# A change to a kernel

A Trainium2 kernel in Tile for eight cores. Each change is traced through the code before it is run; then its result is given, and at the end why.

## The inputs

From the reference program:

~~~python
D_MODEL = 1024
BATCH = 1
SEQ = 512
DEPTH = 2
GRID_W = 64
CTX_LEN = 256
ROPE_THETA = 10000.0
NORM_EPS = 1e-6
SUBLN_EPS = 1e-5
LN_EPS = 1e-5
Q_BLOCK = 128
A_GROUPS = 8
A_WIDTH = D_MODEL // 2
A_GROUP_DIM = A_WIDTH // A_GROUPS
A_CHUNK = 128
B_HEADS = 4
B_HEAD_DIM = 64
B_V_DIM = 2 * B_HEAD_DIM
B_WIDTH = B_HEADS * B_V_DIM
B_QK = B_HEADS * 2 * B_HEAD_DIM
EVEN_IN = 3 * A_WIDTH + 2 * B_QK + 2 * B_WIDTH
EVEN_MIX = A_WIDTH + B_WIDTH
EVEN_SPLITS = (A_WIDTH, 2 * A_WIDTH, 3 * A_WIDTH, 3 * A_WIDTH + B_QK,
               3 * A_WIDTH + 2 * B_QK, 3 * A_WIDTH + 2 * B_QK + B_WIDTH)
C_HEADS = 8
C_NOPE = 128
C_ROPE = 64
C_V = 128
C_Q_RANK = 256
C_KV_RANK = 128
C_WIDTH = C_HEADS * C_V
ODD_IN = C_Q_RANK + C_KV_RANK + C_ROPE + C_WIDTH
ODD_SPLITS = (C_Q_RANK, C_Q_RANK + C_KV_RANK, C_Q_RANK + C_KV_RANK + C_ROPE)
N_EVEN = (DEPTH + 1) // 2
N_ODD = DEPTH // 2
kernel_name = 'hybrid_gmlp_diffattn_mla_prefix_dit'
F32 = jnp.float32
~~~

The reference program's inputs, by name, type and shape, before any split over the cores:

~~~text
x: bfloat16 [1, 512, 1024]
c: bfloat16 [1, 1024]
ctx: bfloat16 [1, 256, 1024]
c_ctx: bfloat16 [1024]
norm_w: bfloat16 [2, 1024]
ada_w: bfloat16 [2, 1024, 3072]
ada_b: bfloat16 [2, 3072]
even_w_in: bfloat16 [1, 1024, 3584]
a_ws: bfloat16 [1, 8, 128, 128]
a_bs: bfloat16 [1, 8, 128]
a_ln_w: bfloat16 [1, 512]
a_ln_b: bfloat16 [1, 512]
b_lq1: bfloat16 [1, 64]
b_lk1: bfloat16 [1, 64]
b_lq2: bfloat16 [1, 64]
b_lk2: bfloat16 [1, 64]
b_subln_w: bfloat16 [1, 128]
even_w_out: bfloat16 [1, 1024, 1024]
odd_w_in: bfloat16 [1, 1024, 1472]
c_q_norm_w: bfloat16 [1, 256]
c_wq_b: bfloat16 [1, 256, 1536]
c_kv_norm_w: bfloat16 [1, 128]
c_wkv_b: bfloat16 [1, 128, 2048]
odd_w_out: bfloat16 [1, 1024, 1024]
final_w: bfloat16 [1024]
~~~

## The kernel

This version passes the check below. Parts that the changes do not touch are left out, as marked.

~~~python
import math
import numpy as np
import concourse.bass as bass
from concourse import mybir
from concourse.libnrt import PhysicalAddress, get_dma_mask_from_physical, logical_to_physical_core_id
BF = mybir.dt.bfloat16
FH = mybir.dt.float16
F32 = mybir.dt.float32
ACT = mybir.ActivationFunctionType
OP = mybir.AluOpType
AX = mybir.AxisListType
GROUPS = [list(range(8))]
CORES = ("core_a", "core_b", "hbm")
PAIRS = ("core_a", "core_b")
P = 128
LAM_INIT = 0.8 - 0.6 * math.exp(-0.3 * 0)
# ... lines 17 to 27 left out
def _tables():
    dim, gw = 64, 64
    half = dim // 2
# ... lines 31 to 48 left out
    for hf in range(2):
# ... lines 50 to 59 left out
        for hf in range(2):
# ... lines 61 to 73 left out
    sel[0, :64] = 1.0
    sel[1, 64:] = 1.0
# ... lines 76 to 83 stand in the diff
    nc = tc.nc
    hp_np, kr_np, mat_np = _tables()
    c_half = nc.inline_tensor(hp_np, name="c_half")
    c_kr = nc.inline_tensor(kr_np, name="c_kr")
    c_mat = nc.inline_tensor(mat_np, name="c_mat")
    pid = nc.sync.partition_id()
    half = pid % 2
    hb = pid // 2
    E = mybir.EngineType
    def after(dma, inst):
        tc.add_manual_dep(dma.ins, inst.ins.name,
                          mybir.DependencyInfo(mybir.DependencyClass.Sync, mybir.DependencyReason.DATA),
                          reason="paced load")
    from contextlib import ExitStack
    with ExitStack() as st:
        sb = st.enter_context(tc.sbuf_pool(name="sb", bufs=1))
        wk = st.enter_context(tc.sbuf_pool(name="wk", bufs=2))
        pbig = st.enter_context(tc.psum_pool(name="pbig", bufs=2))
        pacc = st.enter_context(tc.psum_pool(name="pacc", bufs=2))
        ptr = st.enter_context(tc.psum_pool(name="ptr", bufs=1))
# ... lines 104 to 107 left out
        def acc(name, shape=(P, 512), dt=F32):
            return pacc.tile(list(shape), dt, name=name, tag="acc")
        turn = [0]
        def trp(name, shape, dt=F32):
            n = int(np.prod(shape[1:])) * mybir.dt.size(dt)
            turn[0] ^= 1
            if turn[0] or n > 1536:
                turn[0] = 1
                return ptr.tile(list(shape), dt, name=name, tag="tr")
            return pts.tile(list(shape), dt, name=name, tag="ts")
        dz = sb.tile([P, P], BF, name="dz")
        def warm(n, out):
            for _ in range(n):
                nc.tensor.matmul(out, dz[:], dz[:], start=True, stop=True)
        def tile(name, shape, dt=F32, tag=None):
            return sb.tile(list(shape), dt, name=name, tag=tag or name)
# ... lines 124 to 136 stand in the diff
        A.dma_start(out=rowsA[0:16, :], in_=ins["norm_w"].rearrange("l (b c) -> (l b) c", c=P))
        A.dma_start(out=rowsA[16:22, :], in_=ins["ada_b"].rearrange("l (b c) -> (l b) c", c=P))
# ... lines 139 to 146 stand in the diff
        W = {}
# ... lines 148 to 162 stand in the diff
        G.memset(ones[:], 1.0)
        hones = tile("hones", [P, P], BF)
# ... lines 165 to 167 left out
        one1 = tile("one1", [1, P])
# ... lines 169 to 171 left out
        sel2 = cm2[0:2, 0:P]
        idb = tile("idb", [P, P], BF)
        G.tensor_copy(idb[:], idh)
        idf = tile("idf", [P, P])
        G.tensor_copy(idf[:], idh)
        def rsqrt_ms(out, ss, n, eps):
# ... lines 178 to 183 stand in the diff
        A.activation(out=cth[:], in_=condf[:], func=ACT.Tanh, scale=0.5)
# ... lines 185 to 225 stand in the diff
        xA = big("xA", (P, 2, 8, P), FH)
        xB = acc("xB", (P, 8, P), FH)
# ... lines 228 to 234 stand in the diff
                A.activation(out=junk[:], in_=xt[:, t, :], func=ACT.Square, accum_out=ss0[:, t:t + 1])
        def x_h(t):
            xh[t] = wk.tile([P, 1024], FH, name="xh", tag="xh", bufs=3)
            V.tensor_scalar(out=xh[t][:], in0=xt[:, t, :], scalar1=r0[:, t:t + 1], scalar2=None, op0=OP.mult)
# ... lines 239 to 264 stand in the diff
                               in1=vcA[:, 0:8].unsqueeze(2).to_broadcast([P, 8, 2]), op0=OP.add, op1=OP.mult)
        xm = tile("xm", [P, 8, 384], FH)
        kT = [tile("kT0", [P, 384], FH), tile("kT1", [P, 384], FH)]
        qT = tile("qT", [P, 384], FH)
        dk = acc("dk", (P, P))
# ... lines 270 to 276 stand in the diff
            for k in range(8):
                mm(ps, W[seg][:, k, :], xm[:, k, :], start=(k == 0), stop=(k == 7))
        def rope_rest(seg, ps, dst):
            pre = wk.tile([P, 256], FH, name="pre", tag="pre")
            A.copy(pre[:], ps[:, 0:256])
            A.copy(dst[:, 256:384], ps[:, 256:384])
            t1 = wk.tile([P, 256], F32, name="t1", tag="t1")
            V.tensor_tensor(out=t1[:], in0=ps[:, 0:256], in1=cosF, op=OP.mult)
            pr = acc("pr_" + seg, (P, 256))
# ... lines 286 to 293 stand in the diff
        gv = tile("gv", [P, 3, P])
        st_ = tile("st_", [P, 2, 3])
        ps = acc("ps_av", (P, 3, P))
        for t in range(3):
            for k in range(8):
                mm(ps[:, t, :], xm[:, k, t * P:(t + 1) * P], W["av"][:, k, :], start=(k == 0), stop=(k == 7))
        for t in range(3):
# ... lines 301 to 334 stand in the diff
        for f in range(2):
            nc.sync.dma_start(out=xown[48 * f:48 * f + 32, :], in_=xo_l[bass.ds(pid, 1), f, :, :].rearrange("s j d -> (s j) d"))
            nc.sync.dma_start(out=xown[48 * f + 32:48 * f + 48, :], in_=xo_c[bass.ds(pid, 1), f, :, :].rearrange("s j d -> (s j) d"))
        ckr = tile("ckr", [P, 2, 96])
# ... lines 339 to 345 stand in the diff
        sendA = tile("sendA", [P, 8, 48], BF)
        recA = tile("recA", [P, 8, 48], BF)
        recB = tile("recB", [P, 8, 48], BF)
        ev1 = tile("ev1", [P, 8, 3, 2])
        def send_cols(buf, t):
            return buf[:, 4 * t:4 * t + 4, 0:32] if t < 2 else buf[:, :, 32:48]
# ... lines 352 to 384 stand in the diff
            V.reciprocal(rc[:], sm[t][:])
            D = wk.tile([P, 2, P], BF, name="D", tag="D")
            V.tensor_scalar(out=D[:, 0, :], in0=idb[:], scalar1=rc[:, 0:1], scalar2=None, op0=OP.mult)
            V.tensor_scalar(out=D[:, 1, :], in0=idb[:], scalar1=rc[:, 1:2], scalar2=nlam[:], op0=OP.mult, op1=OP.mult)
            D0[t] = D
        pTs = {}
        def at_tr(t):
            pTs[t] = wk.tile([P, 2, 3, P], BF, name="pT", tag="pT")
            hn = 3 if t < 2 else 1
            for hf in range(2):
# ... lines 395 to 405 stand in the diff
            for hf in range(2):
# ... lines 407 to 419 stand in the diff
            nc.tensor.transpose(op_[:], on[:], idh)
            return V.scalar_tensor_tensor(out=send_cols(sendB, t), in0=tok_cols(op_[:], t), scalar=wsub[:],
                                          in1=tok_cols(zg[:, t * P:(t + 1) * P], t), op0=OP.mult, op1=OP.mult)
        def pair_send(cc, sem, dst, src):
            for arm in tc.SwitchCoreId([E.Pool], n=256):
                rank = arm.logical % 8
# ... lines 426 to 466 stand in the diff
        V.tensor_scalar(out=mom[:].rearrange("p a b -> p (a b)"), in0=ssum[:], scalar1=1.0 / 512, scalar2=None, op0=OP.mult)
        var = tile("var", [P, 3])
        V.tensor_tensor(out=var[:], in0=mom[:, 0, :], in1=mom[:, 0, :], op=OP.mult)
        V.tensor_tensor(out=var[:], in0=mom[:, 1, :], in1=var[:], op=OP.subtract)
# ... lines 471 to 550 stand in the diff
        w1v = ins["odd_w_in"][0].rearrange("(k p) c -> p k c", p=P)
        nc.sync.dma_start(out=W1[:], in_=w1v[:, :, 0:448])
        wkv = tile("wkv", [P, 256], BF)
        nc.sync.dma_start(out=wkv[:], in_=ins["c_wkv_b"][0])
        wq = tile("wq", [P, 2, 192], BF)
# ... lines 556 to 559 left out
        m1 = ev1[:].rearrange("p r j c -> p (r j) c")
# ... lines 561 to 568 stand in the diff
        for b in range(8):
# ... lines 570 to 575 stand in the diff
        ms = pts.tile([P, 96], F32, name="ms", tag="ts")
        for q in range(4):
# ... lines 578 to 602 stand in the diff
                            in1=rs[:].unsqueeze(1).to_broadcast([P, 2, 96]), op=OP.mult)
            for k in (2 * q, 2 * q + 1):
# ... lines 605 to 615 stand in the diff
            mm(msd[:, 1, :], hones[:], dsq[:, 1 + k, :], start=(k == 0), stop=(k == 1))
        lnd = tile("lnd", [P, 2, 96])
        A.activation(out=lnd[:], in_=msd[:], func=ACT.Ln, scale=1.0 / 128, bias=eps6[:])
        rd = tile("rd", [P, 2, 96])
        A.activation(out=rd[:], in_=lnd[:], func=ACT.Exp, scale=-0.5)
# ... lines 621 to 623 left out
        V.tensor_tensor(out=k1t[:], in0=krp[:], in1=ckr[:], op=OP.mult)
        V.tensor_tensor(out=skv[:, 1, :], in0=k1t[:, 0, :], in1=k1t[:, 1, :], op=OP.add)
        V.scalar_tensor_tensor(out=skv[:, 0, :], in0=dn[:, 0, :], scalar=vcB[:, 4:5], in1=rd[:, 0, :], op0=OP.mult, op1=OP.mult)
# ... lines 627 to 639 left out
        with tc.collective(replica_groups=GROUPS, shared_outs=[KV[:], CQ[:]], sems=2) as cc:
# ... lines 641 to 652 stand in the diff
        V.tensor_tensor(out=x1z[:], in0=x1[:].rearrange("p k (f j) -> p k f j", f=2)[:, :, :, 0:32],
# ... lines 654 to 659 left out
        for q in range(2):
# ... lines 661 to 666 stand in the diff
        kn = tile("kn", [P, 2, 384], FH)
# ... lines 668 to 674 left out
        ps = acc("ps_qn")
# ... lines 676 to 678 left out
        ps = acc("ps_qr")
        for k in range(2):
            mm(ps[:], wqr[:, k, :], cqT[k], start=(k == 0), stop=(k == 1))
        V.tensor_tensor(out=qr[:], in0=ps[:], in1=tab[:].rearrange("p s u f j -> p (s u f j)"), op=OP.mult)
        isq = (128 + 64) ** -0.5
        V1 = tile("V1", [P, 6, P], BF)
        sO = tile("sO", [P, 8, 64], BF)
        rO = tile("rO", [P, 8, 64], BF)
        S1, e1, sm1 = {}, {}, {}
        def l1_s(t):
            S1[t] = big("S1")
            for j in range(2):
                mm(S1[t][:, j, 0:384], qn[:, t * P:(t + 1) * P], kn[:, j, :], start=True, stop=False)
                mm(S1[t][:, j, 0:384], qr[:, t * P:(t + 1) * P], krT[:, 384 * j:384 * j + 384], start=False, stop=True)
        nm1 = {}
        def l1_max(t):
            nm = wk.tile([P, 1], F32, name="nm", tag="nm", bufs=4)
            V.reduce_max(out=nm[:], in_=S1[t][:, :, 0:384], axis=AX.XY, negate=True)
            nm8 = wk.tile([P, 1], F32, name="nm8", tag="nm8", bufs=4)
            V.tensor_scalar(out=nm8[:], in0=nm[:], scalar1=isq, scalar2=None, op0=OP.mult)
            nm1[t] = nm8
        def l1_exp(t):
            e = wk.tile([P, 2, 384], BF, name="e0", tag="e0")
            sm1[t] = wk.tile([P, 1], F32, name="sm1", tag="sm1")
            A.activation(out=e[:], in_=S1[t][:, :, 0:384], func=ACT.Exp, scale=isq, bias=nm1[t][:], accum_out=sm1[t][:])
            e1[t] = e
        D1, p1 = {}, {}
        def l1_diag(t):
            rc = wk.tile([P, 1], F32, name="rc1", tag="rc1")
# ... lines 708 to 723 stand in the diff
                mm(O[:], V1[:, j, :], p1[t][:, j // 3, j % 3, :], start=(j == 0), stop=(j == 5))
            A.copy(sO[:, 2 * t:2 * t + 2, :].rearrange("p s j -> p (s j)"), O[:])
        fall = tile("fall", [64, 8, 1024], BF, "Wo")
        G.memset(fall[:], 0.0)
        l1_s(0)
# ... lines 729 to 758 stand in the diff
        with tc.collective(replica_groups=GROUPS, shared_outs=[rO[:]], sems=1) as cc:
            (r,) = cc.sems
            inc = cc.remote_dma_broadcast_einops(rO[:], sO[:], remote_sem=r, rearrange="R p S f -> S p R f")
            H2 = [acc("H2a", (P, 4, 64)), acc("H2b", (P, 4, 64))]
            warm(24, H2[0][:].rearrange("p a b -> p (a b)")[:, 0:P])
            cc.wait_inc(r, inc, acquire=[rO[:]])
# ... lines 765 to 789 left out
        A.activation(out=ln2[:], in_=ss2p[:], func=ACT.Ln, scale=1.0 / 1024, bias=eps6[0:64, :])
        r2 = tile("r2", [64, 1])
        A.activation(out=r2[:], in_=ln2[:], func=ACT.Exp, scale=-0.5)
        A.activation(out=fo[:, 0:512], in_=fT[0][0:64, :, :].rearrange("p a b -> p (a b)"), func=ACT.Copy, scale=r2[:])
        V.tensor_scalar(out=fo[:, 512:1024], in0=fT[1][0:64, :, :].rearrange("p a b -> p (a b)"), scalar1=r2[:], scalar2=None, op0=OP.mult)
        ov = outs[0][0].rearrange("(f s j) d -> f j s d", f=2, s=8)
        with tc.collective(replica_groups=GROUPS, shared_outs=[fall[:]], sems=1) as cc:
            (r,) = cc.sems
# ... lines 798 to 800 left out
            for arm in tc.SwitchCoreId([E.Pool], n=256):
                rank = arm.logical % 8
                pa = PhysicalAddress.from_phys(logical_to_physical_core_id(arm.logical - rank, arm.node_id_4), node_id=arm.node_id_4)
                if rank:
                    cc.remote_dma(fall[:, rank, :], fo[:], remote_sem=r, pid=pa.pnc, routing_id=pa.rid,
                                  dma_engine_mask=get_dma_mask_from_physical(arm.pa.phys, pa.phys))
                else:
                    cc.wait_entry_barrier(synchronizes=[fall[:]])
                    cc.wait_inc(r, total, acquire=[fall[:]])
# ... lines 810 to 813 left out
~~~

## The check

Each version is built for the chip and then run in the instruction-level simulator with its race detector on. The run must end, and the outputs must be finite and agree with the reference within bounds. A version can fail by a data race, a semaphore race, a deadlock, NaN or inf, wrong values, a read of memory that it has not written, or a refusal by the build. The simulator fills memory that was never written with NaN and refuses most reads of bytes that still belong to an earlier tile. Tile gives a tile its slot at its first write; tiles of one tag take their slots in the order in which the code first writes them, while other ready work may be reordered; a deadlock over slots is found when the kernel is built.

## Change 1, to the kernel above

~~~diff
--- before.py
+++ after.py
@@ -76,8 +76,8 @@
     two = np.zeros((P, 2 * P), np.float32)
     for i in range(P):
         d = i % 64
-        two[d, i] = 1.0
-        two[(d + 16 if d % 32 < 16 else d - 16), P + i] = 1.0
+        two[64 + d, i] = 1.0
+        two[64 + (d + 16 if d % 32 < 16 else d - 16), P + i] = 1.0
     mat = np.concatenate([np.eye(P, dtype=np.float32), rot, sel, two], axis=1).astype(np.float16)
     return hp, kr.reshape(8, P, 192), mat
 def kernel(tc, ins, outs):
@@ -124,13 +124,11 @@
         mm = nc.tensor.matmul
         V, A, G = nc.vector, nc.scalar, nc.gpsimd
         nc.gpsimd.memset(dz[:], 0.0)
-        A.preload_act_table_set("gelu_and_others")
+        A.preload_act_table_set("exp_and_others")
         aw = ins["ada_w"]
         cond = tile("cond", [P, 2, 8], BF)
         nc.sync.dma_start(out=cond[:, 0, :], in_=ins["c"][0].rearrange("(p k) -> p k", k=8))
         nc.sync.dma_start(out=cond[:, 1, :], in_=ins["c_ctx"].rearrange("(p k) -> p k", k=8))
-        ada0 = tile("ada0", [P, 8, 384], BF)
-        nc.sync.dma_start(out=ada0[:], in_=aw[0].rearrange("(p k) c -> p k c", k=8))
         cmat = tile("cmat", [P, 2 * P], FH)
         A.dma_start(out=cmat[:], in_=c_mat[:, 0:2 * P])
         rowsA = tile("rowsA", [22, P], BF)
@@ -139,8 +137,12 @@
         xt = tile("xt", [P, 3, 1024], BF, "xt")
         xl_v = ins["x"][0].rearrange("(f t p) d -> p f t d", f=2, p=P)
         xc_v = ins["ctx"][0].rearrange("(f p) d -> p f d", p=P)
-        for t in range(2):
+        def load_x(t):
             nc.sync.dma_start(out=xt[:, t:t + 1, :], in_=xl_v[:, bass.ds(half, 1), t:t + 1, :].rearrange("p f t d -> p (f t) d"))
+        load_x(0)
+        ada0 = tile("ada0", [P, 8, 384], BF)
+        nc.sync.dma_start(out=ada0[:], in_=aw[0].rearrange("(p k) c -> p k c", k=8))
+        load_x(1)
         nc.sync.dma_start(out=xt[:, 2:3, :], in_=xc_v[:, bass.ds(half, 1), :])
         wv = ins["even_w_in"][0].rearrange("(k p) (s h c) -> p k s h c", p=P, s=7, h=4)
         SRC = {"au": 0, "av": 1, "az": 2, "q": 3, "k": 4, "bv": 5, "bz": 6}
@@ -148,15 +150,15 @@
         def load_seg(nm):
             W[nm] = tile("W_" + nm, [P, 8, P], BF)
             return nc.sync.dma_start(out=W[nm][:], in_=wv[:, :, SRC[nm], bass.ds(hb, 1), :].rearrange("p k h c -> p k (h c)"))
-        load_seg("k")
         chalf = tile("chalf", [P, 224])
-        d_half = nc.sync.dma_start(out=chalf[:], in_=c_half[bass.ds(half, 1), :, :].rearrange("a p c -> p (a c)"))
         cm2 = tile("cm2", [P, 3 * P], FH)
         rowsB = tile("rowsB", [13, P], BF)
         aws = tile("aws", [P, 2, P], BF)
         bs2 = tile("bs2", [2, P], BF)
         lnb = tile("lnb", [P, P], BF)
         lv = tile("lv", [1, 4, 64], BF)
+        for i, nm in enumerate(["b_lq1", "b_lk1", "b_lq2", "b_lk2"]):
+            G.dma_start(out=lv[:, i, :], in_=ins[nm][:, :])
         mhalf = tile("mhalf", [P, 4])
         G.memset(mhalf[:], -0.5)
         ones = tile("ones", [P, P], BF)
@@ -178,6 +180,13 @@
             w = ss.shape[-1]
             G.tensor_scalar(out=out, in0=ss, scalar1=1.0 / n, scalar2=eps, op0=OP.mult, op1=OP.add)
             G.tensor_tensor(out=out, in0=out, in1=mhalf[0:ss.shape[0], 0:w], op=OP.pow)
+        lp = tile("lp", [1, 2, 64])
+        G.dma_start(out=rowsB[0:1, :], in_=ins["b_subln_w"][:, :])
+        G.dma_start(out=rowsB[1:2, :], in_=ins["a_ln_w"][:, :])
+        G.dma_start(out=rowsB[2:4, :], in_=ins["c_q_norm_w"][0].rearrange("(b c) -> b c", c=P))
+        G.dma_start(out=rowsB[4:5, :], in_=ins["c_kv_norm_w"][:, :])
+        G.dma_start(out=rowsB[5:13, :], in_=ins["final_w"].rearrange("(b c) -> b c", c=P))
+        G.dma_start(out=bs2[:], in_=ins["a_bs"][0])
         condf = tile("condf", [P, 2, 8])
         V.tensor_copy(condf[:], cond[:])
         cth = tile("cth", [P, 2, 8])
@@ -185,41 +194,37 @@
         V.scalar_tensor_tensor(out=condf[:], in0=cth[:], scalar=1.0, in1=condf[:], op0=OP.add, op1=OP.mult)
         sc = tile("sc", [P, 8, 2], FH)
         V.tensor_scalar(out=sc[:], in0=condf[:].rearrange("p c k -> p k c"), scalar1=0.5, scalar2=None, op0=OP.mult)
+        V.tensor_tensor(out=lp[:], in0=lv[:, 0:4:2, :], in1=lv[:, 1:4:2, :], op=OP.mult)
+        ls = tile("ls", [1, 2])
+        V.reduce_sum(out=ls[:], in_=lp[:], axis=AX.X)
+        le = tile("le", [1, 2])
+        A.activation(out=le[:], in_=ls[:], func=ACT.Exp)
+        A.preload_act_table_set("gelu_and_others")
+        nlam1 = tile("nlam1", [1, 1])
+        V.tensor_tensor(out=nlam1[:], in0=le[:, 1:2], in1=le[:, 0:1], op=OP.subtract)
+        V.tensor_scalar(out=nlam1[:], in0=nlam1[:], scalar1=-LAM_INIT, scalar2=None, op0=OP.add)
         def ada_mm(w, layer, n=0):
-            pmt = trp("pm%d" % layer, (P, 136))
+            pmt = trp("pm%d" % layer, (P, 136)) if layer == 0 else acc("pm1", (P, 136))
             pm = pmt[:, 0:6].rearrange("p (a b) -> p a b", a=3)
             warm(n, pmt[:, 8:136])
             for j in range(3):
                 for k in range(8):
                     mm(pm[:, j, :], w[:, k, j * P:(j + 1) * P], sc[:, k, :], start=(k == 0), stop=(k == 7))
             return pm
+        nlam = tile("nlam", [P, 1])
         def ada_mine(pm, layer):
             mine = tile("mine%d" % layer, [P, 3, 2])
             i = V.tensor_tensor(out=mine[:], in0=pm,
                                 in1=vcA[:, 16 + 3 * layer:19 + 3 * layer].unsqueeze(2).to_broadcast([P, 3, 2]), op=OP.add)
             return mine, i
-        pm0 = ada_mm(ada0, 0, 40)
         vr = trp("vrA", (P, 22), BF)
         nc.tensor.transpose(vr[:], rowsA[:], idb[0:22, 0:22])
         vcA = tile("vcA", [P, 22])
         V.tensor_copy(vcA[:], vr[:])
-        mine0, gate0 = ada_mine(pm0, 0)
+        lps = acc("lps", (P, 1))
+        mm(lps[:], one1[:], nlam1[:], start=True, stop=True)
+        V.tensor_copy(nlam[:], lps[:])
         ev0 = tile("ev0", [P, 8, 3, 2])
-        d = load_seg("q")
-        after(d, gate0)
-        load_seg("av")
-        load_seg("au")
-        nc.sync.dma_start(out=cm2[:], in_=c_mat[:, 2 * P:5 * P])
-        nc.sync.dma_start(out=rowsB[0:1, :], in_=ins["b_subln_w"][:, :])
-        nc.sync.dma_start(out=rowsB[1:2, :], in_=ins["a_ln_w"][:, :])
-        nc.sync.dma_start(out=rowsB[2:4, :], in_=ins["c_q_norm_w"][0].rearrange("(b c) -> b c", c=P))
-        nc.sync.dma_start(out=rowsB[4:5, :], in_=ins["c_kv_norm_w"][:, :])
-        nc.sync.dma_start(out=rowsB[5:13, :], in_=ins["final_w"].rearrange("(b c) -> b c", c=P))
-        for i, nm in enumerate(["b_lq1", "b_lk1", "b_lq2", "b_lk2"]):
-            nc.sync.dma_start(out=lv[:, i, :], in_=ins[nm][:, :])
-        nc.sync.dma_start(out=aws[:], in_=ins["a_ws"][0].rearrange("g p q -> p g q"))
-        nc.sync.dma_start(out=bs2[:], in_=ins["a_bs"][0])
-        nc.sync.dma_start(out=lnb[:], in_=ins["a_ln_b"][:, :].to_broadcast([P, P]))
         ss0 = tile("ss0", [P, 3])
         r0 = tile("r0", [P, 3])
         xh = {}
@@ -228,7 +233,7 @@
         xp = {0: xA[:, 0], 1: xA[:, 1], 2: xB[:]}
         def x_sq(t):
             junk = wk.tile([P, 1024], BF, name="junk", tag="junk")
-            if t == 1:
+            if t == 2:
                 V.scalar_tensor_tensor(out=junk[:], in0=xt[:, t, :], scalar=1.0, in1=xt[:, t, :], op0=OP.mult, op1=OP.mult,
                                        accum_out=ss0[:, t:t + 1])
             else:
@@ -239,26 +244,40 @@
         def x_tr(t):
             for k in range(8):
                 nc.tensor.transpose(xp[t][:, k, :], xh[t][:, k * P:(k + 1) * P], idh)
-        for t in range(3):
-            x_sq(t)
+        x_sq(0)
+        rsqrt_ms(r0[:, 0:1], ss0[:, 0:1], 1024.0, 1e-6)
+        x_h(0)
+        x_tr(0)
+        kps = trp("ps_k", (P, 384))
+        pm0 = ada_mm(ada0, 0)
+        mine0, gate0 = ada_mine(pm0, 0)
+        x_sq(1)
+        x_sq(2)
         with tc.collective(replica_groups=GROUPS, shared_outs=[ev0[:]], sems=1) as cc:
             (r,) = cc.sems
             inc = cc.remote_dma_broadcast_einops(ev0[:], mine0[:], remote_sem=r, repeat="R p j c -> S p R j c")
-            for t in range(3):
+            for t in (1, 2):
                 rsqrt_ms(r0[:, t:t + 1], ss0[:, t:t + 1], 1024.0, 1e-6)
-            cosT = tile("cosT", [P, 4, 64])
-            sinT = tile("sinT", [P, 4, 64])
-            for i, tb in enumerate([cosT, sinT]):
-                G.tensor_tensor(out=tb[:], in0=chalf[:, 72 * i:72 * i + 4].unsqueeze(2).to_broadcast([P, 4, 64]),
-                                in1=chalf[:, 72 * i + 8:72 * i + 72].unsqueeze(1).to_broadcast([P, 4, 64]), op=OP.mult)
             cc.wait_inc(r, inc, acquire=[ev0[:]])
+        cosT = tile("cosT", [P, 4, 64])
+        sinT = tile("sinT", [P, 4, 64])
+        for i, tb in enumerate([cosT, sinT]):
+            G.tensor_tensor(out=tb[:], in0=chalf[:, 72 * i:72 * i + 4].unsqueeze(2).to_broadcast([P, 4, 64]),
+                            in1=chalf[:, 72 * i + 8:72 * i + 72].unsqueeze(1).to_broadcast([P, 4, 64]), op=OP.mult)
+        d = load_seg("k")
+        after(d, gate0)
+        nc.sync.dma_start(out=chalf[:], in_=c_half[bass.ds(half, 1), :, :].rearrange("a p c -> p (a c)"))
+        load_seg("q")
+        load_seg("av")
+        load_seg("au")
+        nc.sync.dma_start(out=cm2[:], in_=c_mat[:, 2 * P:5 * P])
+        nc.sync.dma_start(out=aws[:], in_=ins["a_ws"][0].rearrange("g p q -> p g q"))
+        nc.sync.dma_start(out=lnb[:], in_=ins["a_ln_b"][:, :].to_broadcast([P, P]))
         m0 = ev0[:].rearrange("p r j c -> p (r j) c")
         cosF = cosT[:].rearrange("p a b -> p (a b)")
         sinF = sinT[:].rearrange("p a b -> p (a b)")
-        kps = trp("ps_k", (P, 384))
-        for t in range(3):
+        for t in (1, 2):
             x_h(t)
-            warm(12, kps[:, 0:P])
             x_tr(t)
         s0 = tile("s0", [P, 8, 2])
         V.scalar_tensor_tensor(out=s0[:], in0=m0[:, 8:16, :], scalar=1.0,
@@ -270,7 +289,12 @@
         for k in range(8):
             V.tensor_scalar(out=xm[:, k, 0:256].rearrange("p (a b) -> p a b", a=2), in0=xA[:, :, k, :],
                             scalar1=s0[:, k, 0:1], scalar2=m0[:, k, 0:1], op0=OP.mult, op1=OP.add)
-            A.activation(out=xm[:, k, 256:384], in_=xB[:, k, :], func=ACT.Identity, scale=s0[:, k, 1:2], bias=m0[:, k, 1:2])
+        for k in range(8):
+            if k < 6:
+                A.activation(out=xm[:, k, 256:384], in_=xB[:, k, :], func=ACT.Identity, scale=s0[:, k, 1:2], bias=m0[:, k, 1:2])
+            else:
+                V.tensor_scalar(out=xm[:, k, 256:384], in0=xB[:, k, :], scalar1=s0[:, k, 1:2], scalar2=m0[:, k, 1:2],
+                                op0=OP.mult, op1=OP.add)
             warm(2, dk[:])
             mm(kps[:], W["k"][:, k, :], xm[:, k, :], start=(k == 0), stop=(k == 7))
         def proj(ps, seg):
@@ -286,8 +310,15 @@
             mm(pr[:], roth, pre[:], start=True, stop=True)
             t2 = wk.tile([P, 256], F32, name="t2", tag="t2")
             V.tensor_tensor(out=t2[:], in0=pr[:], in1=sinF, op=OP.mult)
-            V.tensor_tensor(out=dst[:, 0:256], in0=t1[:], in1=t2[:], op=OP.add)
-        rope_rest("k", kps, kT[0][:])
+            return V.tensor_tensor(out=dst[:, 0:256], in0=t1[:], in1=t2[:], op=OP.add)
+        gate_k = rope_rest("k", kps, kT[0][:])
+        d = load_seg("bv")
+        after(d, gate_k)
+        ada1 = tile("ada1", [P, 8, 384], BF)
+        for i in range(2):
+            nc.sync.dma_start(out=ada1[:, 4 * i:4 * i + 4, :], in_=aw[1].rearrange("(p k) c -> p k c", k=8)[:, 4 * i:4 * i + 4, :])
+        load_seg("az")
+        load_seg("bz")
         qps = trp("ps_q", (P, 384))
         proj(qps[:], "q")
         rope_rest("q", qps, qT[:])
@@ -301,34 +332,9 @@
             A.activation(out=gv[:, t, :], in_=ps[:, t, :], func=ACT.Gelu, accum_out=st_[:, 0, t:t + 1])
         for t in range(3):
             j2 = wk.tile([P, P], F32, name="j2", tag="j2")
-            stat_gate = A.activation(out=j2[:], in_=gv[:, t, :], func=ACT.Square, accum_out=st_[:, 1, t:t + 1])
+            V.scalar_tensor_tensor(out=j2[:], in0=gv[:, t, :], scalar=1.0, in1=gv[:, t, :], op0=OP.mult, op1=OP.mult,
+                                   accum_out=st_[:, 1, t:t + 1])
         stall = tile("stall", [P, 8, 6])
-        load_seg("bv")
-        ps_au = trp("ps_au", (P, 384))
-        proj(ps_au[:], "au")
-        gu = tile("gu", [P, 384])
-        A.activation(out=gu[:], in_=ps_au[:], func=ACT.Gelu)
-        A.preload_act_table_set("exp_and_others")
-        vr = trp("vrB", (P, 13), BF)
-        nc.tensor.transpose(vr[:], rowsB[:], idb[0:13, 0:13])
-        vcB = tile("vcB", [P, 13])
-        V.tensor_copy(vcB[:], vr[:])
-        wsT = tile("wsT", [P, 2, P], BF)
-        tp = acc("wstp", (P, 2, P), BF)
-        for g in range(2):
-            nc.tensor.transpose(tp[:, g, :], aws[:, g, :], idb[:])
-        V.tensor_copy(wsT[:], tp[:])
-        cps = acc("cps", (P, P))
-        for g in range(2):
-            mm(cps[64 * g:64 * g + 64, :], lnb[:, 64 * g:64 * g + 64], wsT[:, g, :], start=True, stop=False)
-            mm(cps[64 * g:64 * g + 64, :], sel2[:, 64 * g:64 * g + 64], bs2[:], start=False, stop=True)
-        Cm = tile("Cm", [P, P])
-        V.tensor_scalar(out=Cm[:], in0=cps[:], scalar1=0.5, scalar2=None, op0=OP.mult)
-        d = load_seg("az")
-        after(d, stat_gate)
-        load_seg("bz")
-        ada1 = tile("ada1", [P, 8, 384], BF)
-        nc.sync.dma_start(out=ada1[:], in_=aw[1].rearrange("(p k) c -> p k c", k=8))
         xown = tile("xown", [96, 1024], BF)
         xo_l = ins["x"][0].rearrange("(f s j) d -> s f j d", f=2, s=8)
         xo_c = ins["ctx"][0].rearrange("(f s j) d -> s f j d", f=2, s=8)
@@ -339,7 +345,7 @@
         nc.sync.dma_start(out=ckr[:].rearrange("p a b -> p (a b)"), in_=c_kr[bass.ds(pid, 1), :, :].rearrange("s p c -> p (s c)"))
         Wo = tile("Wo", [P, 8, 1024], BF, "Wo")
         wov = ins["even_w_out"][0].rearrange("(k p) c -> p k c", p=P)
-        for i in range(2):
+        for i in range(3):
             nc.sync.dma_start(out=Wo[:, 2 * i:2 * i + 2, :], in_=wov[:, 2 * i:2 * i + 2, :])
         Vt = [tile("Vt0", [P, 3, P], FH), tile("Vt1", [P, 3, P], FH)]
         sendB = tile("sendB", [P, 8, 48], BF)
@@ -352,33 +358,30 @@
         def tok_cols(ap, t):
             return ap.rearrange("p (s j) -> p s j", j=32 if t < 2 else 16)
         sm, es, S0, Ot = {}, {}, {}, {}
-        def at_s(t, hfs=(0, 1)):
+        def at_s(t, hfs=(0, 1), ms_=(0, 1)):
             if t not in S0:
                 S0[t] = [big("S"), big("S")]
-            for hf in hfs:
-                for m in range(2):
+            for m in ms_:
+                for hf in hfs:
                     ql = qT[64 * m:64 * m + 64, t * P:(t + 1) * P]
                     lo, hi = (0, 384) if t < 2 else (256, 384)
                     mm(S0[t][m][:, hf, 0:hi - lo], ql, kT[hf][64 * m:64 * m + 64, lo:hi], start=True, stop=True)
         nm8s = {}
-        def at_max(t):
+        def at_max(t, m):
             n = 384 if t < 2 else 128
-            nm8s[t] = []
-            for m in range(2):
-                nm = wk.tile([P, 1], F32, name="nm", tag="nm", bufs=4)
-                V.reduce_max(out=nm[:], in_=S0[t][m][:, :, 0:n], axis=AX.XY, negate=True)
-                nm8 = wk.tile([P, 1], F32, name="nm8", tag="nm8", bufs=4)
-                V.tensor_scalar(out=nm8[:], in0=nm[:], scalar1=0.125, scalar2=None, op0=OP.mult)
-                nm8s[t].append(nm8)
-        def at_exp(t):
+            nm = wk.tile([P, 1], F32, name="nm", tag="nm", bufs=4)
+            V.reduce_max(out=nm[:], in_=S0[t][m][:, :, 0:n], axis=AX.XY, negate=True)
+            nm8 = wk.tile([P, 1], F32, name="nm8", tag="nm8", bufs=4)
+            V.tensor_scalar(out=nm8[:], in0=nm[:], scalar1=0.125, scalar2=None, op0=OP.mult)
+            nm8s[t, m] = nm8
+        def at_exp(t, m):
             n = 384 if t < 2 else 128
-            sm[t] = wk.tile([P, 2], F32, name="sm", tag="sm")
-            es[t] = []
-            for m in range(2):
-                e = wk.tile([P, 2, 384], BF, name="e%d" % m, tag="e%d" % m)
-                A.activation(out=e[:, :, 0:n], in_=S0[t][m][:, :, 0:n], func=ACT.Exp, scale=0.125, bias=nm8s[t][m][:],
-                             accum_out=sm[t][:, m:m + 1])
-                es[t].append(e)
+            if m == 0:
+                sm[t] = wk.tile([P, 2], F32, name="sm", tag="sm")
+            e = wk.tile([P, 2, 384], BF, name="e%d" % m, tag="e%d" % m)
+            A.activation(out=e[:, :, 0:n], in_=S0[t][m][:, :, 0:n], func=ACT.Exp, scale=0.125, bias=nm8s[t, m][:],
+                         accum_out=sm[t][:, m:m + 1])
+            es[t, m] = e
         D0 = {}
         def at_diag(t):
             rc = wk.tile([P, 2], F32, name="rc", tag="rc")
@@ -395,11 +398,8 @@
                 tp = acc("pTp", (P, 3, P))
                 for i in range(hn):
                     for m in range(2):
-                        mm(tp[:, i, :], es[t][m][:, hf, i * P:(i + 1) * P], D0[t][:, m, :], start=(m == 0), stop=(m == 1))
-                if hf == 0:
-                    A.copy(pTs[t][:, 0, 0:hn, :], tp[:, 0:hn, :])
-                else:
-                    V.tensor_copy(pTs[t][:, 1, 0:hn, :], tp[:, 0:hn, :])
+                        mm(tp[:, i, :], es[t, m][:, hf, i * P:(i + 1) * P], D0[t][:, m, :], start=(m == 0), stop=(m == 1))
+                A.copy(pTs[t][:, hf, 0:hn, :], tp[:, 0:hn, :])
         def at_o(t):
             O = trp("O", (P, P))
             n = 3 if t < 2 else 1
@@ -407,13 +407,19 @@
                 for i in range(n):
                     mm(O[:], pTs[t][:, hf, i, :], Vt[hf][:, i if t < 2 else 2, :], start=(hf == 0 and i == 0), stop=(hf == 1 and i == n - 1))
             Ot[t] = O
-        def at_post(t):
-            O = Ot[t]
-            so = wk.tile([P, 1], F32, name="so", tag="so")
-            j2 = wk.tile([P, P], F32, name="j2", tag="j2")
-            A.activation(out=j2[:], in_=O[:], func=ACT.Square, accum_out=so[:])
-            ro = wk.tile([P, 1], F32, name="ro", tag="ro")
-            rsqrt_ms(ro[:], so[:], 128.0, 1e-5)
+        post = {}
+        def at_post(t, hold=None):
+            if hold is not False:
+                O = Ot[t]
+                so = wk.tile([P, 1], F32, name="so", tag="so")
+                j2 = wk.tile([P, P], F32, name="j2", tag="j2")
+                A.activation(out=j2[:], in_=O[:], func=ACT.Square, accum_out=so[:])
+                ro = wk.tile([P, 1], F32, name="ro", tag="ro")
+                rsqrt_ms(ro[:], so[:], 128.0, 1e-5)
+                post[t] = (O, ro)
+                if hold:
+                    return None
+            O, ro = post[t]
             on = wk.tile([P, P], FH, name="on", tag="on")
             V.tensor_scalar(out=on[:], in0=O[:], scalar1=ro[:], scalar2=None, op0=OP.mult)
             op_ = acc("onT", (P, P), FH)
@@ -426,41 +432,62 @@
                 pa = PhysicalAddress.from_phys(logical_to_physical_core_id(arm.logical - rank + (rank ^ 1), arm.node_id_4), node_id=arm.node_id_4)
                 cc.remote_dma(dst, src, remote_sem=sem, pid=pa.pnc, routing_id=pa.rid,
                               dma_engine_mask=get_dma_mask_from_physical(arm.pa.phys, pa.phys))
-        lp = tile("lp", [1, 2, 64])
         with tc.collective(replica_groups=GROUPS, shared_outs=[kT[1][:], Vt[1][:], stall[:]], sems=3) as cc:
             rk, rv, r = cc.sems
             pair_send(cc, rk, kT[1][:], kT[0][:])
-            G.tensor_tensor(out=lp[:], in0=lv[:, 0:4:2, :], in1=lv[:, 1:4:2, :], op=OP.mult)
+            at_s(0, hfs=(0,))
+            ps_au = trp("ps_au", (P, 384))
+            proj(ps_au[:], "au")
+            gu = tile("gu", [P, 384])
+            A.activation(out=gu[:], in_=ps_au[:], func=ACT.Gelu)
+            A.preload_act_table_set("exp_and_others")
             inc = cc.remote_dma_broadcast_einops(stall[:], st_[:].rearrange("p a b -> p (a b)"), remote_sem=r, repeat="R p f -> S p R f")
+            cc.wait_inc(rk, 16, acquire=[kT[1][:]])
+            at_s(0, hfs=(1,))
+            at_max(0, 0)
+            at_exp(0, 0)
+            at_max(0, 1)
+            at_exp(0, 1)
             ps_v = trp("ps_v", (P, 3, P))
             for t in range(3):
                 for k in range(8):
                     mm(ps_v[:, t, :], xm[:, k, t * P:(t + 1) * P], W["bv"][:, k, :], start=(k == 0), stop=(k == 7))
             V.tensor_copy(Vt[0][:], ps_v[:])
-            cc.wait_inc(rk, 16, acquire=[kT[1][:]])
             pair_send(cc, rv, Vt[1][:], Vt[0][:])
-            at_s(0)
-            at_max(0)
-            ls = tile("ls", [1, 2])
-            V.reduce_sum(out=ls[:], in_=lp[:], axis=AX.X)
-            le = tile("le", [1, 2])
-            A.activation(out=le[:], in_=ls[:], func=ACT.Exp)
-            at_exp(0)
-            nlam1 = tile("nlam1", [1, 1])
-            V.tensor_tensor(out=nlam1[:], in0=le[:, 1:2], in1=le[:, 0:1], op=OP.subtract)
-            V.tensor_scalar(out=nlam1[:], in0=nlam1[:], scalar1=-LAM_INIT, scalar2=None, op0=OP.add)
-            lps = acc("lps", (P, 1))
-            mm(lps[:], one1[:], nlam1[:], start=True, stop=True)
-            nlam = tile("nlam", [P, 1])
-            V.tensor_copy(nlam[:], lps[:])
+            at_s(1)
+            vr = trp("vrB", (P, 13), BF)
+            nc.tensor.transpose(vr[:], rowsB[:], idb[0:13, 0:13])
+            wsT = tile("wsT", [P, 2, P], BF)
+            tp = acc("wstp", (P, 2, P), BF)
+            for g in range(2):
+                nc.tensor.transpose(tp[:, g, :], aws[:, g, :], idb[:])
+            vcB = tile("vcB", [P, 13])
+            V.tensor_copy(vcB[:], vr[:])
+            V.tensor_copy(wsT[:], tp[:])
+            at_diag(0)
             cc.wait_inc(r, inc, acquire=[stall[:]])
             cc.wait_inc(rv, 16, acquire=[Vt[1][:]])
+        at_tr(0)
+        at_max(1, 0)
+        at_exp(1, 0)
+        at_max(1, 1)
+        at_exp(1, 1)
+        ps = trp("ps_az", (P, 384))
+        proj(ps[:], "az")
+        tz = wk.tile([P, 384], F32, name="tz", tag="tz")
+        A.activation(out=tz[:], in_=ps[:], func=ACT.Tanh, scale=0.5)
+        uz = tile("uz", [P, 384])
+        V.scalar_tensor_tensor(out=uz[:], in0=tz[:], scalar=1.0, in1=ps[:], op0=OP.add, op1=OP.mult)
+        G.tensor_tensor(out=uz[:], in0=uz[:], in1=gu[:], op=OP.mult)
+        at_s(2)
+        at_o(0)
+        at_diag(1)
         wsub = tile("wsub", [P, 1])
         G.tensor_scalar(out=wsub[:], in0=vcB[:, 0:1], scalar1=0.5 * (1.0 - LAM_INIT), scalar2=None, op0=OP.mult)
         wln = tile("wln", [P, 1])
         G.tensor_scalar(out=wln[:], in0=vcB[:, 1:2], scalar1=0.5, scalar2=None, op0=OP.mult)
         smk = tile("smk", [P, 8, 6])
-        V.tensor_tensor(out=smk[:], in0=stall[:], in1=chalf[:, 216:224].unsqueeze(2).to_broadcast([P, 8, 6]), op=OP.mult)
+        G.tensor_tensor(out=smk[:], in0=stall[:], in1=chalf[:, 216:224].unsqueeze(2).to_broadcast([P, 8, 6]), op=OP.mult)
         ssum = tile("ssum", [P, 6])
         V.reduce_sum(out=ssum[:], in_=smk[:].rearrange("p r s -> p s r"), axis=AX.X)
         mom = tile("mom", [P, 2, 3])
@@ -471,80 +498,67 @@
         V.tensor_scalar(out=var[:], in0=var[:], scalar1=0.0, scalar2=None, op0=OP.max)
         rln = tile("rln", [P, 3])
         rsqrt_ms(rln[:], var[:], 1.0, 1e-5)
-        at_s(1)
-        at_diag(0)
-        at_max(1)
-        at_tr(0)
-        at_exp(1)
-        ps = trp("ps_az", (P, 384))
-        proj(ps[:], "az")
-        tz = wk.tile([P, 384], F32, name="tz", tag="tz")
-        A.activation(out=tz[:], in_=ps[:], func=ACT.Tanh, scale=0.5)
-        uz = tile("uz", [P, 384])
-        V.scalar_tensor_tensor(out=uz[:], in0=tz[:], scalar=1.0, in1=ps[:], op0=OP.add, op1=OP.mult)
-        G.tensor_tensor(out=uz[:], in0=uz[:], in1=gu[:], op=OP.mult)
-        at_s(2)
-        at_o(0)
-        at_max(2)
-        at_diag(1)
         at_tr(1)
-        at_exp(2)
+        at_max(2, 0)
+        at_exp(2, 0)
+        at_max(2, 1)
+        at_exp(2, 1)
+        pm1 = ada_mm(ada1, 1)
+        mine1, _ = ada_mine(pm1, 1)
         ps = trp("ps_bz", (P, 384))
         proj(ps[:], "bz")
         tz = wk.tile([P, 384], F32, name="tz", tag="tz")
         A.activation(out=tz[:], in_=ps[:], func=ACT.Tanh, scale=0.5)
         zg = tile("zg", [P, 384])
         V.scalar_tensor_tensor(out=zg[:], in0=tz[:], scalar=1.0, in1=ps[:], op0=OP.add, op1=OP.mult)
-        at_post(0)
-        at_o(1)
-        vn = tile("vn", [P, 3, P], FH)
-        for t in range(3):
-            V.tensor_scalar(out=vn[:, t, :], in0=gv[:, t, :], scalar1=mom[:, 0, t:t + 1], scalar2=rln[:, t:t + 1],
-                            op0=OP.subtract, op1=OP.mult)
-        mx = acc("mx", (P, 3, P))
-        for g in range(2):
-            for t in range(3):
-                mm(mx[64 * g:64 * g + 64, t, :], vn[:, t, 64 * g:64 * g + 64], wsT[:, g, :], start=True, stop=True)
-        at_diag(2)
-        ta = tile("ta", [P, 3, P])
-        V.scalar_tensor_tensor(out=ta[:], in0=mx[:], scalar=wln[:], in1=Cm[:].unsqueeze(1).to_broadcast([P, 3, P]),
-                               op0=OP.mult, op1=OP.add)
-        for t in range(3):
-            gate_a = V.tensor_tensor(out=send_cols(sendA, t), in0=tok_cols(ta[:, t, :], t), in1=tok_cols(uz[:, t * P:(t + 1) * P], t), op=OP.mult)
-        at_tr(2)
-        at_o(2)
-        at_post(1)
-        pm1 = ada_mm(ada1, 1)
-        mine1, _ = ada_mine(pm1, 1)
         with tc.collective(replica_groups=GROUPS, shared_outs=[recA[:], recB[:], ev1[:]], sems=3) as cc:
             ra, rb, rm = cc.sems
+            im = cc.remote_dma_broadcast_einops(ev1[:], mine1[:], remote_sem=rm, repeat="R p j c -> S p R j c")
+            at_diag(2)
+            at_post(0)
+            at_o(1)
+            vn = tile("vn", [P, 3, P], FH)
+            for t in range(3):
+                G.tensor_scalar(out=vn[:, t, :], in0=gv[:, t, :], scalar1=mom[:, 0, t:t + 1], scalar2=rln[:, t:t + 1],
+                                op0=OP.subtract, op1=OP.mult)
+            at_tr(2)
+            cps = acc("cps", (P, P))
+            for g in range(2):
+                mm(cps[64 * g:64 * g + 64, :], lnb[:, 64 * g:64 * g + 64], wsT[:, g, :], start=True, stop=False)
+                mm(cps[64 * g:64 * g + 64, :], sel2[:, 64 * g:64 * g + 64], bs2[:], start=False, stop=True)
+            Cm = tile("Cm", [P, P])
+            A.activation(out=Cm[:], in_=cps[:], func=ACT.Copy, scale=0.5)
+            at_post(1)
+            at_o(2)
+            mx = acc("mx", (P, 3, P))
+            for g in range(2):
+                for t in range(3):
+                    mm(mx[64 * g:64 * g + 64, t, :], vn[:, t, 64 * g:64 * g + 64], wsT[:, g, :], start=True, stop=True)
+            ta = tile("ta", [P, 3, P])
+            V.scalar_tensor_tensor(out=ta[:], in0=mx[:], scalar=wln[:], in1=Cm[:].unsqueeze(1).to_broadcast([P, 3, P]),
+                                   op0=OP.mult, op1=OP.add)
+            at_post(2, hold=True)
+            for t in range(3):
+                gate_a = V.tensor_tensor(out=send_cols(sendA, t), in0=tok_cols(ta[:, t, :], t), in1=tok_cols(uz[:, t * P:(t + 1) * P], t), op=OP.mult)
             ia = cc.remote_dma_broadcast_einops(recA[:], sendA[:], remote_sem=ra, rearrange="R p S f -> S p R f")
-            gate_b = at_post(2)
+            gate_b = at_post(2, hold=False)
             ib = cc.remote_dma_broadcast_einops(recB[:], sendB[:], remote_sem=rb, rearrange="R p S f -> S p R f")
-            im = cc.remote_dma_broadcast_einops(ev1[:], mine1[:], remote_sem=rm, repeat="R p j c -> S p R j c")
             xop = trp("xop", (P, 8, 96), BF)
             for k in range(8):
                 nc.tensor.transpose(xop[:, k, :], xown[:, k * P:(k + 1) * P], idb[0:96, 0:96])
             xoT = tile("xoT", [P, 8, 96], BF)
             A.copy(xoT[:], xop[:])
             A.preload_act_table_set("natural_log_exp_and_others")
-            def expand(name, src, n, dt=F32, eng=G):
+            def expand(name, src, dt=F32, eng=G):
                 t = tile(name, [P, 8, 2, 48], dt)
                 for f in range(2):
                     eng.tensor_copy(t[:, :, f, 0:32], src[:, :, 0:1].to_broadcast([P, 8, 32]))
                     eng.tensor_copy(t[:, :, f, 32:48], src[:, :, 1:2].to_broadcast([P, 8, 16]))
                 return t[:].rearrange("p k f j -> p k (f j)")
-            g0e = expand("g0e", m0[:, 16:24, :], 96)
-            tab = tile("tab", [P, 4, 2, 2, 32])
-            for f in range(2):
-                for u in range(2):
-                    G.tensor_tensor(out=tab[:, :, u, f, :], in0=chalf[:, 144 + 4 * f:148 + 4 * f].unsqueeze(2).to_broadcast([P, 4, 32]),
-                                    in1=chalf[:, 152 + 32 * u:184 + 32 * u].unsqueeze(1).to_broadcast([P, 4, 32]), op=OP.mult)
+            cc.wait_inc(rm, im, acquire=[ev1[:]])
+            g0e = expand("g0e", m0[:, 16:24, :], eng=V)
             cc.wait_inc(ra, ia, acquire=[recA[:]])
             cc.wait_inc(rb, ib, acquire=[recB[:]])
-            cc.wait_inc(rm, im, acquire=[ev1[:]])
-        d = nc.sync.dma_start(out=Wo[:, 4:6, :], in_=wov[:, 4:6, :])
-        after(d, gate_a)
         d = nc.sync.dma_start(out=Wo[:, 6:8, :], in_=wov[:, 6:8, :])
         after(d, gate_b)
         W1 = tile("W1", [P, 8, 448], BF)
@@ -561,8 +575,8 @@
         s1 = tile("s1", [P, 8, 2])
         V.scalar_tensor_tensor(out=s1[:], in0=m1[:, 8:16, :], scalar=1.0,
                                in1=vcA[:, 8:16].unsqueeze(2).to_broadcast([P, 8, 2]), op0=OP.add, op1=OP.mult)
-        s1e = expand("s1e", s1[:], 96, eng=V)
-        t1h = expand("t1h", m1[:, 0:8, :], 96, FH, eng=V)
+        s1e = expand("s1e", s1[:], eng=V)
+        t1h = expand("t1h", m1[:, 0:8, :], FH, eng=V)
         Hq = [acc("H0", (P, 2, 96)), acc("H1", (P, 2, 96)), big("H2", (P, 2, 96)), big("H3", (P, 2, 96))]
         rA = recA[:].rearrange("p (h f) j -> p h (f j)", f=2)
         rB = recB[:].rearrange("p (h f) j -> p h (f j)", f=2)
@@ -570,6 +584,8 @@
             for h in range(4):
                 mm(Hq[b // 2][:, b % 2, :], Wo[:, h, b * P:(b + 1) * P], rA[:, h, :], start=(b % 2 == 0 and h == 0), stop=False,
                    skip_group_check=True)
+        dn = ptr.tile([P, 4, 96], F32, name="dn", tag="tr")
+        warm(24, dn[:].rearrange("p a b -> p (a b)")[:, 0:P])
         h1 = tile("h1", [P, 8, 96])
         h1s = tile("h1s", [P, 8, 96])
         hsq = tile("hsq", [P, 8, 96], BF)
@@ -578,25 +594,35 @@
             for b in (2 * q, 2 * q + 1):
                 for h in range(4):
                     mm(Hq[q][:, b % 2, :], Wo[:, 4 + h, b * P:(b + 1) * P], rB[:, h, :], start=False, stop=(h == 3), skip_group_check=True)
+        def down(k, mv, first, last):
+            for i, (w, n) in enumerate([(W1[:, k, 256:384], P), (W1[:, k, 0:128], P), (W1[:, k, 128:256], P), (W1[:, k, 320:448], P)]):
+                mm(dn[0:n, i, :], w, mv, start=(first and i == 0), stop=last, skip_group_check=True)
+        for k in range(8):
+            down(k, t1h[:, k, :], k == 0, False)
         for q in range(4):
             sl = slice(2 * q, 2 * q + 2)
             V.tensor_tensor(out=h1[:, sl, :], in0=Hq[q][:], in1=g0e[:, sl, :], op=OP.mult)
-            V.tensor_tensor(out=h1[:, sl, :], in0=h1[:, sl, :], in1=xoT[:, sl, :], op=OP.add)
+            (G if q < 2 else V).tensor_tensor(out=h1[:, sl, :], in0=h1[:, sl, :], in1=xoT[:, sl, :], op=OP.add)
             A.activation(out=hsq[:, sl, :], in_=h1[:, sl, :], func=ACT.Square)
             for bb in (2 * q, 2 * q + 1):
                 mm(ms[:], ones[:], hsq[:, bb, :], start=(bb == 0), stop=(bb == 7))
+        tab = tile("tab", [P, 4, 2, 2, 32])
+        for f in range(2):
+            for u in range(2):
+                G.tensor_tensor(out=tab[:, :, u, f, :], in0=chalf[:, 144 + 4 * f:148 + 4 * f].unsqueeze(2).to_broadcast([P, 4, 32]),
+                                in1=chalf[:, 152 + 32 * u:184 + 32 * u].unsqueeze(1).to_broadcast([P, 4, 32]), op=OP.mult)
+        wqr = tile("wqr", [P, 2, P], BF)
+        G.tensor_copy(wqr[:, :, 0:64], wq[:, :, 128:192])
+        wsrc = wq[:, :, 128:192].rearrange("p k (s a b) -> p k s a b", s=2, a=2)
+        wdst = wqr[:, :, 64:128].rearrange("p k (s a b) -> p k s a b", s=2, a=2)
+        for a in range(2):
+            G.tensor_copy(wdst[:, :, :, a, :], wsrc[:, :, :, 1 - a, :])
         for q in range(2):
             V.tensor_tensor(out=h1s[:, 4 * q:4 * q + 4, :], in0=h1[:, 4 * q:4 * q + 4, :], in1=s1e[:, 4 * q:4 * q + 4, :], op=OP.mult)
         lnv = tile("lnv", [P, 96])
         A.activation(out=lnv[:], in_=ms[:], func=ACT.Ln, scale=1.0 / 1024, bias=eps6[:])
         rs = tile("rs", [P, 96])
         A.activation(out=rs[:], in_=lnv[:], func=ACT.Exp, scale=-0.5)
-        dn = ptr.tile([P, 4, 96], F32, name="dn", tag="tr")
-        def down(k, mv, first, last):
-            for i, (w, n) in enumerate([(W1[:, k, 256:384], P), (W1[:, k, 0:128], P), (W1[:, k, 128:256], P), (W1[:, k, 384:448], 64)]):
-                mm(dn[0:n, i, :], w, mv, start=(first and i == 0), stop=last, skip_group_check=True)
-        for k in range(8):
-            down(k, t1h[:, k, :], k == 0, False)
         x1 = tile("x1", [P, 8, 96], FH)
         for q in range(4):
             V.tensor_tensor(out=x1[:, 2 * q:2 * q + 2, :], in0=h1s[:, 2 * q:2 * q + 2, :],
@@ -605,11 +631,11 @@
                 down(k, x1[:, k, :], False, k == 7)
         dsq = tile("dsq", [P, 3, 96], BF)
         A.activation(out=dsq[:], in_=dn[:, 0:3, :], func=ACT.Square)
-        krh = tile("krh", [64, 96], FH)
-        V.tensor_copy(krh[:], dn[0:64, 3, :])
+        krh = tile("krh", [P, 96], FH)
+        V.tensor_copy(krh[:], dn[:, 3, :])
         krp = acc("krp", (P, 2, 96))
         for d_ in range(2):
-            mm(krp[:, d_, :], cm2[0:64, P + P * d_:2 * P + P * d_], krh[:], start=True, stop=True)
+            mm(krp[:, d_, :], cm2[:, P + P * d_:2 * P + P * d_], krh[:], start=True, stop=True)
         msd = pts.tile([P, 2, 96], F32, name="msd", tag="ts")
         mm(msd[:, 0, :], ones[:], dsq[:, 0, :], start=True, stop=True)
         for k in range(2):
@@ -641,12 +667,6 @@
             ra, rb = cc.sems
             inc = cc.remote_dma_broadcast_einops(KV[:], skv[:], remote_sem=ra, repeat="R p a c -> S p a R c")
             inc2 = cc.remote_dma_broadcast_einops(CQ[:], sq[:].rearrange("p a f j -> p a (f j)"), remote_sem=rb, repeat="R p a c -> S p a R c")
-            wqr = tile("wqr", [P, 2, P], BF)
-            V.tensor_copy(wqr[:, :, 0:64], wq[:, :, 128:192])
-            wsrc = wq[:, :, 128:192].rearrange("p k (s a b) -> p k s a b", s=2, a=2)
-            wdst = wqr[:, :, 64:128].rearrange("p k (s a b) -> p k s a b", s=2, a=2)
-            for a in range(2):
-                V.tensor_copy(wdst[:, :, :, a, :], wsrc[:, :, :, 1 - a, :])
             cc.wait_inc(ra, inc, acquire=[KV[:]])
             cc.wait_inc(rb, inc2, acquire=[CQ[:]])
         x1z = tile("x1z", [P, 8, 2, 32], FH)
@@ -661,6 +681,8 @@
             tz1 = wk.tile([P, 4, 64], F32, name="tz1", tag="tz1")
             A.activation(out=tz1[:], in_=Z[q][:], func=ACT.Tanh, scale=0.5)
             V.scalar_tensor_tensor(out=zs[:, 4 * q:4 * q + 4, :], in0=tz1[:], scalar=1.0, in1=Z[q][:], op0=OP.add, op1=OP.mult)
+        fall = tile("fall", [64, 8, 1024], BF, "Wo")
+        G.memset(fall[:], 0.0)
         ckvT = KV[:, 0, :, :].rearrange("p r c -> p (r c)")
         krT = KV[:, 1, :, :].rearrange("p r c -> p (r c)")
         cqT = [CQ[:, k, :, :].rearrange("p r c -> p (r c)") for k in range(2)]
@@ -708,16 +730,16 @@
             V.reciprocal(rc[:], sm1[t][:])
             D1[t] = wk.tile([P, P], FH, name="D1", tag="D1")
             V.tensor_scalar(out=D1[t][:], in0=idh, scalar1=rc[:], scalar2=None, op0=OP.mult)
+        tps = {}
         def l1_tr(t):
+            for hf in range(2):
+                tps[hf] = acc("pTp", (P, 3, P))
+                for i in range(3):
+                    mm(tps[hf][:, i, :], e1[t][:, hf, i * P:(i + 1) * P], D1[t][:], start=True, stop=True)
+        def l1_ev(t):
             p1[t] = wk.tile([P, 2, 3, P], BF, name="pT", tag="pT")
-            for hf in range(2):
-                tp = acc("pTp", (P, 3, P))
-                for i in range(3):
-                    mm(tp[:, i, :], e1[t][:, hf, i * P:(i + 1) * P], D1[t][:], start=True, stop=True)
-                if hf == 0:
-                    A.copy(p1[t][:, 0], tp[:])
-                else:
-                    V.tensor_copy(p1[t][:, 1], tp[:])
+            A.copy(p1[t][:, 0], tps[0][:])
+            V.tensor_copy(p1[t][:, 1], tps[1][:])
         def l1_o(t):
             O = trp("O1", (P, P))
             for j in range(6):
@@ -729,30 +751,35 @@
         l1_s(1)
         l1_max(0)
         l1_exp(0)
+        vp = [acc("vp", (P, 3, P)), acc("vp", (P, 3, P))]
         for q in range(2):
-            vp = acc("vp", (P, 3, P))
             for j in range(3):
-                mm(vp[:, j, :], ckvT[:, (3 * q + j) * P:(3 * q + j + 1) * P], wkv[:, P:2 * P], start=True, stop=True)
-            A.copy(V1[:, 3 * q:3 * q + 3, :], vp[:])
+                mm(vp[q][:, j, :], ckvT[:, (3 * q + j) * P:(3 * q + j + 1) * P], wkv[:, P:2 * P], start=True, stop=True)
         l1_max(1)
+        A.copy(V1[:, 0:3, :], vp[0][:])
         l1_exp(1)
+        V.tensor_copy(V1[:, 3:6, :], vp[1][:])
         l1_s(2)
         l1_diag(0)
         l1_tr(0)
         l1_max(2)
+        l1_s(3)
+        l1_ev(0)
+        l1_exp(2)
         l1_o(0)
-        l1_s(3)
-        l1_exp(2)
         l1_diag(1)
         l1_tr(1)
         l1_max(3)
+        l1_ev(1)
+        l1_exp(3)
         l1_o(1)
-        l1_exp(3)
         l1_diag(2)
         l1_tr(2)
+        l1_ev(2)
         l1_o(2)
         l1_diag(3)
         l1_tr(3)
+        l1_ev(3)
         l1_o(3)
         A.preload_act_table_set("natural_log_exp_and_others")
         fo = tile("fo", [64, 1024], BF)
~~~

### Trace

1. The hunks, in order.
 - `two`: nonzero rows move from 0–63 to 64–127.
 - Prologue: another table preload; `load_x(0)` comes before `ada0`, `load_x(1)` after it.
 - `load_seg("k")` and the `chalf` load are removed here; the `lv` loads go to the G queue.
 - The `rowsB` and `bs2` loads go to G. `lp`, `ls`, `le`, `nlam1` and `nlam` are computed early, with `lps` in tag "acc". `pm1` moves to "acc".
 - x tile 0 is normalised early. `kps` and `pm0` change order in `trp`. `cosT`/`sinT` move behind the first collective, and the loads of `k`, `chalf`, `q`, `av`, `au`, `cm2`, `aws`, `lnb` follow them.
 - `xm` columns 256:384 are split between A and V. The `bv`, `ada1`, `az`, `bz` loads are paced by `gate_k`.
 - Attention layer 0: `at_max` and `at_exp` per map, `at_post` in two halves, the order of "tr"/"ts"/"acc" tiles changed.
 - Layer 1: `dn` earlier, `down` weight 320:448, `krh` 128 rows, `tab`/`wqr` on G, `fall` earlier, `l1_ev` split from `l1_tr`.

2. `two` and `krh`. `mat` has columns eye 0:128, rot 128:256, sel 256:384, two 384:640, and `cm2` takes 256:640, so `cm2[:, P + P * d_:2 * P + P * d_]` is `two`. The fourth weight `W1[:, k, 320:448]` ends exactly at column 448. Its output rows 0–63 are columns 320:384 and rows 64–127 are 384:448, the rope part. Rows 64+d of `two` pick these; for d=63 the row is 127, and the swap is 64+47. Rows 0–63 of `two` are zero and meet finite data. `krh` is filled over all 128 partitions. The values match the old ones.

3. The lambda chain. Do the operands exist? `lv` is written by four `G.dma_start` calls before `V.tensor_tensor(out=lp[:], in0=lv[...]`. `ls`, `le` and `nlam1` follow in order. `one1` is created above; its filling is among the lines left out. `V.tensor_copy(nlam[:], lps[:])` precedes `at_diag(0)`. `vcA` is assigned before the call `ada_mine(pm0, 0)`. This closes.

4. The moved constant `chalf`. Before the change, `d_half = nc.sync.dma_start(out=chalf[:], ...)` stands right after `chalf = tile("chalf", [P, 224])`, ahead of every reader. That line is deleted. Who writes `chalf` before its first read now? After the collective the new text is, in this order:
 `cosT = tile("cosT", [P, 4, 64])`, `sinT = ...`, then
 `G.tensor_tensor(out=tb[:], in0=chalf[:, 72 * i:72 * i + 4]..., in1=chalf[:, 72 * i + 8:72 * i + 72]...)`, then
 `d = load_seg("k")`, `after(d, gate0)`, and only then
 `nc.sync.dma_start(out=chalf[:], in_=c_half[bass.ds(half, 1), :, :]...)`.
 For i=0 the read covers columns 0:4 and 8:72; for i=1 columns 72:76 and 80:144. All lie in `chalf`, and the one printed load of it comes afterwards.

5. Could dependency tracking turn the order round? Dependencies are recorded as instructions are traced. When the two multiplies are traced, no write of `chalf` exists, so they receive no read-after-write edge. The later DMA receives a write-after-read edge on them, which fixes the wrong order: read, then load. `after(d, gate0)` concerns only the load of `W["k"]`. No schedule that keeps the recorded edges lets the load land before the read.

6. Could an omitted line write `chalf`? The lines left out before this point are ones the change does not touch, and the deleted line was a complete load of the tile. A second load there would make both the old and the new one redundant. Nothing printed gives such a write. The reads are thus of bytes no instruction has written. As a tile takes its slot at first write, the read also comes before `chalf` owns one. If it were let through, NaN would enter `cosT` and `sinT`, then `t1`, `t2` and `kT[0]`.

7. Later `chalf` readers, `smk` and `tab`, come after the DMA in the code and close.

8. PSUM turns. `vrA` gets "tr", `kps` (384 × 4 = 1536 bytes, not above 1536) gets "ts", `pm0` gets "tr", `qps` "ts", `ps_au` "tr", `ps_v` "ts", `vrB` "tr", `ps_az` "ts", `O` for t=0 "tr", `ps_bz` "ts", `O` for t=1 "tr", `O` for t=2 "ts", `xop` "tr". Each earlier holder has its last reader before the next write: `at_post(0)` is before `at_o(1)`, `zg` is before `at_o(2)`, `at_post(1)` is before `xop`. `dn` follows `xoT`, and `ms` follows `at_post(2, hold=False)`. No cycle is seen.

9. Big and wk tiles. `at_s(1)` comes after both `at_exp(0, m)` calls, and `at_s(2)` after both for t=1, so the two "big" slots free in time. The third `pT` comes after `at_o(0)`; the third `e0`/`e1` come after `at_tr(0)`. In layer 1, `l1_s(2)` follows `l1_exp(0)` and `l1_s(3)` follows `l1_exp(1)`; each `l1_ev` empties both "acc" slots before the next `l1_tr`.

10. Engine legality. The new G operations read `stall`, `chalf`, `gv`, `mom`, `rln`, `h1`, `xoT`, `wq`: all SBUF. The Trainium skill's PSUM page bars GpSimd from PSUM; `cps`, `mx` and `Hq` are read by A or V only. `fall` shares tag "Wo" and its memset comes after the last `Wo` matmul. These close.

11. Weighing. The only fault found is the read of `chalf` ahead of its only printed load, on every schedule and on every core, early in layer 0. It is met as a read of unwritten memory; NaN downstream would be its consequence, and a refusal by the build of a tile read before it has a slot is the alternative label. The forecast is that the version fails with a read of memory never written.

Verdict before the run: it reads memory that it has not written, or goes out of bounds (chance of passing: 4 in 100).

### Result

The version read memory that it had not written, or went out of bounds.

~~~text
concourse.bass_interp.WorkerFailure: Worker process crashed during simulation: 1 (exit code 1), 2 (exit code 1), 3 (exit code 1), 4 (exit code 1), 6 (exit code 1), 7 (exit code 1), 8 (exit code 1)
Worker 1 raised RuntimeError: Attempt to read data for sbuf tensor chalf_133 (id: 12) accessed memory that's uninitialized
(The other workers' errors are in this exception's `raised`, and on stderr.)
~~~

## Trying a fix

Trace steps 4 and 5 found this fault: the uninitialized `chalf_133` in the message of worker 1 is `chalf`, read by the `cosT`/`sinT` multiplies traced before its load. Moving the multiplies behind that load supplies the edge and keeps the load order after `load_seg("k")`.

~~~diff
--- before.py
+++ after.py
@@ -260,4 +260,7 @@
                 rsqrt_ms(r0[:, t:t + 1], ss0[:, t:t + 1], 1024.0, 1e-6)
             cc.wait_inc(r, inc, acquire=[ev0[:]])
+        d = load_seg("k")
+        after(d, gate0)
+        nc.sync.dma_start(out=chalf[:], in_=c_half[bass.ds(half, 1), :, :].rearrange("a p c -> p (a c)"))
         cosT = tile("cosT", [P, 4, 64])
         sinT = tile("sinT", [P, 4, 64])
@@ -265,7 +268,4 @@
             G.tensor_tensor(out=tb[:], in0=chalf[:, 72 * i:72 * i + 4].unsqueeze(2).to_broadcast([P, 4, 64]),
                             in1=chalf[:, 72 * i + 8:72 * i + 72].unsqueeze(1).to_broadcast([P, 4, 64]), op=OP.mult)
-        d = load_seg("k")
-        after(d, gate0)
-        nc.sync.dma_start(out=chalf[:], in_=c_half[bass.ds(half, 1), :, :].rearrange("a p c -> p (a c)"))
         load_seg("q")
         load_seg("av")
~~~

The load of `chalf` is now traced first, so both multiplies wait for it, and `cosF` and `sinF` are still taken afterwards. No tile, slot or semaphore count is added. The remaining risk is a later fault that the crash hid: the reordered PSUM tiles, or `fall`, which is now created twice under tag "Wo". The first `fall` has no use after its memset, so its slot should come free. Both look sound, so a pass is likely. Chance of passing: 84 in 100.

The patched version passed the check.

The pass confirms that a `chalf` load traced ahead of both multiplies ends the read of unwritten bytes, and that the duplicate `fall` passes the simulator; the patched version was not run on a chip. The patch cures the fault and gives up no part of the change, since the load order stays. Moving only the `chalf` load above the loop is another place to mend, which no run tested.

## Why change 1 failed

The deciding rule is Tile's read/write tracking in program order: an access gets edges only from accesses already traced. Before the change, the deleted `d_half` load stood right after the tile was made, ahead of every reader, so each reader waited for it. On a chip (not run) the multiplies would compute the rotary tables from whatever SBUF held there, and these enter `kT[0]` and `qT`, so a chip would be harmed too.

The trace in hindsight. The forecast was right. Steps 4 and 5 decided it, and the columns that step 4 gives hold on a recount.

Step 1 is false in "`fall` earlier": the change adds an earlier `fall` tile and memset, but no hunk removes the old pair of lines ahead of `l1_s(0)`, so both stand in the failing and in the patched version. Step 8's turns hold on the printed code: from `turn = [0]` the printed calls give `vrA` "tr", `kps` "ts" and `pm0` "tr"; only an unseen earlier `trp` call could shift them.

Step 6 rested on left-out lines, and the message confirms that none of them had written the bytes of `chalf` that were read. Step 3 likewise leaves the filling of `one1` unseen. The patched version keeps the lines of steps 2, 8, 9 and 10, so its pass settles their doubts for the simulator.

To carry over. When a change moves a tile's only load within a Tile kernel, list every reader of that tile and check that the load still precedes the first of them in program order, because a read traced before the write gets no wait on it.
